# A change to a kernel

A Trainium2 kernel in raw Bass. Each change is traced through the code before it is run; then its result is given, and at the end why.

## The inputs

From the reference program:

~~~python
D_MODEL = 1024
BATCH = 1
SEQ = 512
DEPTH = 2
MEM_LEN = 256
EPS = 1e-6
ATTN_HEADS = 4
ATTN_HEAD_DIM = 64
ATTN_WIDTH = ATTN_HEADS * ATTN_HEAD_DIM
DILATED_PATTERNS = ((128, 1), (512, 4), (2048, 16))
WINDOW_BLOCK = 128
ROPE_THETA = 500000.0
ROPE_DIM = ATTN_HEAD_DIM // 4
CONV_GROUPS = 4
CONV_WIDTH = D_MODEL // 4
CONV_K = 3
GDN_HEADS = 4
GDN_HEAD_DIM = 128
GDN_WIDTH = GDN_HEADS * GDN_HEAD_DIM
GDN_CONV_K = 4
GDN_CHUNK = 64
MIX_WIDTH = ATTN_WIDTH + CONV_WIDTH + GDN_WIDTH
IN_SPLITS = (ATTN_WIDTH, ATTN_WIDTH, ATTN_WIDTH,
             CONV_WIDTH, CONV_WIDTH, CONV_WIDTH,
             GDN_WIDTH, GDN_WIDTH, GDN_WIDTH, GDN_HEADS, GDN_HEADS, GDN_WIDTH)
IN_WIDTH = 3 * ATTN_WIDTH + 3 * CONV_WIDTH + 4 * GDN_WIDTH + 2 * GDN_HEADS
XATTN_HEADS = 4
XATTN_HEAD_DIM = D_MODEL // XATTN_HEADS
XATTN_WIDTH = XATTN_HEADS * XATTN_HEAD_DIM
FFN_HIDDEN = -(-8 * D_MODEL // (3 * 256)) * 256
GRID_W = 64
CTX_LEN = 256
HEAD_DIM = 64
ROPE_THETA_2 = 10000.0
def setup_inputs(seed=0):
    out = dict(first_inputs(seed))
    for name, value in second_inputs(seed + 1).items():
        if name != "x":
            out[name + "_2"] = value
    return out
def setup_inputs(seed=0):
    import zlib
    import numpy as np
    out = dict(_drawn_inputs(seed))
    spreads = {}
    factors = {'gdn_norm': 3.819,
     'norm_xattn_pre': 2.991,
     'norm_xattn_post': 2.98,
     'norm_ffn_pre': 2.729,
     'norm_ffn_post': 3.915,
     'ctx_2': 8.0,
     'c_ctx_2': 3.63,
     'mod_b_2': 8.0,
     'norm_g_2': 8.0,
     'a_q_gain_2': 8.0,
     'a_k_gain_2': 8.0,
     'b_sink_2': 8.0,
     'c_dw_b_2': 60.599,
     'c_ln_g_2': 32.172,
     'c_ln_b_2': 64.0,
     'd_rpb_2': 169.419}
    for name, (base, spread) in spreads.items():
        noise = np.random.default_rng([zlib.crc32(name.encode()), seed]).standard_normal(out[name].shape)
        drawn = base * np.exp(spread * noise) if base else spread * noise
        out[name] = __import__('jax').numpy.asarray(drawn.astype(out[name].dtype))
    for name, factor in factors.items():
        out[name] = (out[name] * factor).astype(out[name].dtype)
    return out
~~~

## The kernel

This version passes the check below. Parts that the changes do not touch are left out, as marked.

~~~python
from contextlib import ExitStack
import numpy as np
import concourse.bass as bass
from concourse import mybir
P = 128
D = 1024
KC = D // P
S = 512
TT = S // P
M = 256
MT = M // P
DEPTH = 2
EPS = 1e-6
AH, AD = 4, 64
GH, GD = 4, 128
# ... lines 16 to 18 left out
FH = 2816
FC = FH // P
# ... lines 21 to 23 left out
CC = 4
# ... lines 25 to 27 left out
RAW, SPLIT = 3, 2
UNROLL = RAW * SPLIT
# ... lines 30 to 33 left out
def in_jobs():
    jobs = []
    for h in range(GH):
        jobs += [(f"gk{h}", GKK + P * h, P), (f"gq{h}", GQ + P * h, P), (f"gv{h}", GV + P * h, P)]
    jobs.insert(3, ("ab", GA, 2 * GH))
    for c in range(2):
        jobs += [(f"aq{c}", AQ + P * c, P), (f"ak{c}", AK + P * c, P), (f"av{c}", AV + P * c, P)]
    for c in range(2):
        jobs += [(f"cg{c}", CG + P * c, P), (f"cx{c}", CX + P * c, P), (f"cb{c}", CB + P * c, P)]
    jobs += [(f"gg{h}", GG + P * h, P) for h in range(GH)]
    return jobs
# ... lines 45 to 83 left out
def packed_weights(inputs):
# ... lines 85 to 91 left out
    tiles = blocks.reshape(-1, KC, P, P).transpose(0, 2, 1, 3)
# ... lines 93 to 126 left out
def packed_params(inputs):
    c = param_columns()
    out = np.zeros((P, c.n), np.float32)
    def put(name, a):
        at, width = c[name]
# ... lines 132 to 171 left out
def constants():
# ... lines 173 to 175 left out
    def put(name, a):
        at, width = c[name]
# ... lines 178 to 225 left out
class Book:
    def __init__(self, known=None):
        self.known = known
        self.marks, self.count, self.jobs, self.tiles = {}, {}, {}, 0
        self.uses, self.next_bank, self.held = [0] * BANKS, 0, set()
        self.sem = None
# ... lines 232 to 234 left out
    def done(self, name, *key, by=1):
        self.count[name] = self.count.get(name, 0) + by
        self.mark((name, *key), name, self.count[name])
        return self.sem(name), by
    def loaded(self, name, *key):
        return self.done(name, *key, by=16)
    def when(self, *event):
        name, value = self.known.marks[event] if self.known else ("start", 1)
        if name == "bank_free":
            n, use = self.known.jobs[value]
            name, value = f"bank_free{n}", use + 1
        return self.sem(name), value
    def claim(self, pe, banks, *key, hold=False):
        n = self.next_bank
        while n in self.held:
            n = (n + 1) % BANKS
        self.next_bank = (n + 1) % BANKS
        assert key not in self.jobs, key
        self.jobs[key] = n, self.uses[n]
        if self.uses[n]:
            pe.wait_ge(self.sem(f"bank_free{n}"), self.uses[n])
        self.uses[n] += 1
        if hold:
            self.held.add(n)
        return banks[n]
    def release(self, *key):
        self.held.discard(self.jobs[key][0])
    def filled(self, *key):
        return self.done("bank_filled", *key)
    def bank(self, eng, banks, *key):
        eng.wait_ge(*self.when("bank_filled", *key))
        return banks[self.known.jobs[key][0] if self.known else 0]
    def freed(self, *key, also=None):
        n = self.known.jobs[key][0] if self.known else 0
        if also:
            self.mark(also, "bank_free", key)
        return self.sem(f"bank_free{n}"), 1
    def tile_used(self, *key):
        self.tiles += 1
        if key:
            self.mark(("bank_filled", *key), "w_used", self.tiles)
        return self.sem("w_used"), 1
def build(nc, dram, out, book, stop=None):
    f32, f32r, i32 = mybir.dt.float32, mybir.dt.float32r, mybir.dt.int32
    ALU, ACT, AX = mybir.AluOpType, mybir.ActivationFunctionType, mybir.AxisListType
    done, loaded, when = book.done, book.loaded, book.when
# ... lines 281 to 283 left out
    def sem(name):
        if name not in sems:
            sems[name] = ctx.enter_context(nc.semaphore(name))
        return sems[name]
    book.sem = sem
    def sb(stack, name, shape, dt=f32):
        return stack.enter_context(nc.sbuf_tensor(name, shape, dt))
    with ctx:
        hT = sb(ctx, "hT", [P, KC, S])
        w_raw = sb(ctx, "w_raw", [P, RAW, KC * P])
        w_hi = sb(ctx, "w_hi", [P, SPLIT, KC * P], f32r)
# ... lines 295 to 298 left out
        rstd = sb(ctx, "rstd", [P, S])
        mod = sb(ctx, "mod", [P, DEPTH, 3 * KC, 2])
        mod_sum = sb(ctx, "mod_sum", [P, 2, P])
        mod_gain = sb(ctx, "mod_gain", [P, 2, KC])
        cond = sb(ctx, "cond", [P, KC, 2])
        col = sb(ctx, "col", [P, 256])
        with ExitStack() as a1:
            a_hi = sb(a1, "a_hi", [P, KC, S], f32r)
            a_lo = sb(a1, "a_lo", [P, KC, S], f32r)
# ... lines 308 to 312 left out
            mod_raw = sb(a1, "mod_raw", [P, 2, KC * P])
# ... lines 314 to 330 left out
        with ExitStack() as u1:
            g_qkv = sb(u1, "g_qkv", [P, 12, S])
            g_gate = sb(u1, "g_gate", [P, GH, S])
            with ExitStack() as u1a:
# ... lines 335 to 338 left out
                s_buf = sb(u1a, "s_buf", [P, 3, S])
# ... lines 340 to 355 left out
        with ExitStack() as u2:
# ... lines 357 to 359 left out
            y_x = sb(u2, "y_x", [P, KC, S])
# ... lines 361 to 392 left out
        banks = [ctx.enter_context(nc.psum_tensor(f"bank{i}", [P, 512], f32)) for i in range(BANKS)]
# ... lines 394 to 396 left out
        def G(name, c):
            return par[:, pc[name][0] + c:pc[name][0] + c + 1]
        def head(ap, h):
            return ap[:, P * h:P * h + P]
        ones, ident = C("ones"), C("ident")
        filled, freed = book.filled, book.freed
        def claim(pe, *key, hold=False):
            return book.claim(pe, banks, *key, hold=hold)
        def bank(eng, *key):
            return book.bank(eng, banks, *key)
        tiles = book.known.tiles if book.known else UNROLL * 2
        turns = tiles // UNROLL
        def load_tile(sp, t, slot, first):
            if not first:
                sp.wait_ge(sem("w_split"), t - (RAW - 1))
            sp.dma_start(w_raw[:, slot, :], dram["w_tiles"][t]).then_inc(sem(f"w_loaded{slot}"), 16)
        def load_weights(sp):
            for t in range(RAW):
                load_tile(sp, t, t, True)
            with sp.Fori(1, tiles // RAW, 1) as n:
                for s in range(RAW):
                    load_tile(sp, n * RAW + s, s, False)
            for t in range(RAW * (tiles // RAW), tiles):
                load_tile(sp, t, t % RAW, False)
        def wait_tile(eng, t, uses, raw, first):
# ... lines 422 to 460 stand in the diff
                pass
        def product_steps(pe, key, inputs, kc=KC, width=P, need=None):
            outs = [claim(pe, name, *key, hold=True) for name, _, _, _ in inputs]
            for k in range(kc):
                t, b = divmod(blocks[0], KC)
                if b == 0:
                    pe.wait_ge(sem("w_split"), t + 1)
                if need:
                    for event in need(k):
                        pe.wait_ge(*when(*event))
                wh = w_hi[:, t % SPLIT, b * P:b * P + width]
                wl = w_lo[:, t % SPLIT, b * P:b * P + width]
                for i, (name, hi, lo, n) in enumerate(inputs):
                    o = outs[i][:width, :n]
                    pe.matmul(o, wh, hi[:, k, :n], start=k == 0, stop=False)
                    pe.matmul(o, wh, lo[:, k, :n], start=False, stop=False)
                    mm = pe.matmul(o, wl, hi[:, k, :n], start=False, stop=k == kc - 1)
                    last = i == len(inputs) - 1
                    if k == kc - 1 and not last:
                        mm.then_inc(*filled(name, *key))
                if b == KC - 1:
                    mm.then_inc(*book.tile_used(*((name, *key) if k == kc - 1 else ())))
                elif k == kc - 1:
                    mm.then_inc(*filled(name, *key))
                blocks[0] += 1
                if k == kc - 1:
                    for name, _, _, _ in inputs:
                        book.release(name, *key)
                yield
# ... lines 490 to 494 left out
        def high_act(act, key, gain, src, hi, n, sources, c):
            act.wait_ge(*when(*sources(c)))
            act.activation(hi[:, c, :n], src[:, c, :n], ACT.Copy, scale=G(gain, c)).then_inc(*done("hi", *key, c))
        def squares_act(act, key, src, n, wait=None):
# ... lines 499 to 504 left out
        def rms_act(act, key, n, scale=1.0 / D):
            b = bank(act, "ssq", *key)
            act.activation(col[:, 0:n // P], b[:, 0:n // P], ACT.Sqrt, bias=C("eps"), scale=scale)\
               .then_inc(*freed("ssq", *key, also=("rms", *key)))
        def rstd_act(act, key, n):
            b = bank(act, "rstd", *key)
            act.activation(rstd[:, :n], b[:, :n], ACT.Copy).then_inc(*freed("rstd", *key, also=("rstd_in", *key)))
# ... lines 512 to 520 left out
        def spread_dve(dve, key, n):
            m = n // P
            dve.wait_ge(*when("rms", *key))
# ... lines 524 to 538 left out
        def post_norm_act(act, key, y, between=None, rms=True):
            for c in range(KC):
                if between:
                    between(c)
                b = bank(act, "y", *key, c)
                act.activation(y[:, c, :], b[:, :], ACT.Copy).then_inc(*freed("y", *key, c, also=("y_in", *key, c)))
                act.wait_ge(*when("y_in", *key, c))
                if c >= 2:
                    act.wait_ge(*when("sq_added", *key, c - 2))
                act.activation(sq[:, c % 2, :], y[:, c, :], ACT.Square).then_inc(*done("sq", *key, c))
            if rms:
                rms_act(act, key, S)
# ... lines 551 to 563 left out
        def post_scale_dve(dve, key, gain, y, b, c):
            dve.scalar_tensor_tensor(out=y[:, c, :], in0=y[:, c, :], scalar=G(gain, c), in1=b[:, :],
                                     op0=ALU.mult, op1=ALU.mult)\
               .then_inc(*(freed("rstd", *key, also=("y_normed", *key, c)) if c == KC - 1
# ... lines 568 to 576 left out
        def split_act(act, src, c, key, n=S, hi=None):
            act.activation((a_hi if hi is None else hi)[:, c, :n], src, ACT.Copy).then_inc(*done("hi", *key, c))
        def split_dve(dve, src, c, key, n=S, hi=None, lo=None):
# ... lines 580 to 585 left out
        def att_scores_pe(pe, key, u, unit):
            for i, (k0, nk, mms, _) in enumerate(unit["parts"]):
# ... lines 588 to 590 left out
                mm.then_inc(*filled("s", *key, u, i))
        def att_turn_pe(pe, key, u, unit, s):
            pe.wait_ge(*when("p", *key, u))
            c = 0
            for i, (k0, nk, _, _) in enumerate(unit["parts"]):
# ... lines 596 to 599 left out
                mm.then_inc(*filled("pt", *key, u, i))
        def att_values_pe(pe, key, units, us, pt, vt):
# ... lines 602 to 614 left out
            for o in range(len(vt(0, head_no))):
                b = claim(pe, "o", *key, us[-1], o)
                for n, kt in enumerate(order):
                    lo, hi = spans[kt]
                    v = vt(kt, head_no)[o]
                    mm = pe.matmul(b[:v.shape[-1], lo - base:hi - base], v, pt[:, kt, lo - base:hi - base],
                                   start=n == 0, stop=n == len(order) - 1, skip_group_check=True)
                mm.then_inc(*filled("o", *key, us[-1], o))
        def head_end(units, u):
# ... lines 624 to 630 stand in the diff
            pending = None
            for u in range(len(units) + ahead + 1):
# ... lines 633 to 639 stand in the diff
                v = u - ahead
                if 0 <= v < len(units):
                    att_turn_pe(pe, key, v, units[v], s)
                    if head_end(units, v):
                        pending = v
            if fill:
                for _ in fill:
# ... lines 647 to 653 stand in the diff
                if u >= ns:
                    dve.wait_ge(*when("bank_filled", "pt", *key, u - ns, len(units[u - ns]["parts"]) - 1))
                c = 0
                for i, (k0, nk, _, mask) in enumerate(parts):
                    b = bank(dve, "s", *key, u, i)
                    m = C("zero").broadcast_to([P, nk]) if mask is None else mask
                    if i:
                        dve.wait_ge(*when("s_in", *key, u, i - 1))
                    first = units[u]["sink"] if units[u].get("sink") is not None else -3.0e38
                    dve.tensor_tensor_reduce(s[:, u % ns, c:c + nk], b[:, :nk], m, 1.0,
                                             att_col(u, i - 1) if i else first, ALU.add, ALU.max,
                                             att_col(u, i))\
                       .then_inc(*freed("s", *key, u, i, also=("s_in", *key, u, i)))
                    c += nk
                dve.wait_ge(*when("s_in", *key, u, len(parts) - 1))
                if u >= 2:
                    dve.wait_ge(*when("p", *key, u - 2))
                dve.tensor_scalar(att_col(u, 2), att_col(u, len(parts) - 1), -1.0, None, ALU.mult)\
                   .then_inc(*done("max", *key, u))
            def divide(u):
                n = sum(nk for _, nk, _, _ in units[u]["parts"])
                dve.wait_ge(*when("exp", *key, u))
                if units[u].get("sink") is not None:
                    dve.tensor_tensor(att_col(u, 3), att_col(u, 3), att_col(u, 5), ALU.add)\
                       .then_inc(*done("sum_sink", *key, u))
                    dve.wait_ge(*when("sum_sink", *key, u))
                dve.reciprocal(att_col(u, 4), att_col(u, 3)).then_inc(*done("rsum", *key, u))
                dve.wait_ge(*when("rsum", *key, u))
                dve.tensor_scalar(s[:, u % ns, :n], s[:, u % ns, :n], att_col(u, 4), None, ALU.mult)\
                   .then_inc(*done("p", *key, u))
            for u in range(len(units) + 1):
                if u < len(units):
                    if before:
                        before(u)
# ... lines 688 to 693 stand in the diff
            for u in range(len(units) + ns):
                if u < len(units):
                    n = sum(nk for _, nk, _, _ in units[u]["parts"])
                    act.wait_ge(*when("max", *key, u))
                    if units[u].get("sink") is not None:
                        act.activation(att_col(u, 5), units[u]["sink"], ACT.Exp, bias=att_col(u, 2))\
                           .then_inc(*done("exp_sink", *key, u))
                    act.activation(s[:, u % ns, :n], s[:, u % ns, :n], ACT.Exp, bias=att_col(u, 2),
# ... lines 702 to 706 left out
                if 0 <= v < len(units):
                    unit = units[v]
                    for i, (k0, nk, _, _) in enumerate(unit["parts"]):
                        b = bank(act, "pt", *key, v, i)
                        base = units[group_of(units, v)[0]]["q0"]
                        q0 = unit["q0"] - base
                        act.activation(pt[:, k0 // P:(k0 + nk) // P, q0:q0 + P],
                                       b[:, :nk].rearrange("p (k q) -> p k q", q=P), ACT.Copy)\
                           .then_inc(*freed("pt", *key, v, i, also=("pt_in", *key, v, i)))
                    if head_end(units, v):
# ... lines 717 to 723 stand in the diff
        def conv_index(name):
            return int(name[2]) + {"gq": 0, "gk": 4, "gv": 8}[name[:2]]
        def att_units(l):
            units = []
            for h in range(AH):
                lo = AD * (h % 2)
                for t in range(TT):
                    q = a_qk[lo:lo + AD, 2 * (h // 2), P * t:P * t + P]
                    k = a_qk[lo:lo + AD, 2 * (h // 2) + 1, 0:P * (t + 1)]
                    units.append({"head": h, "group": h, "q0": P * t,
                                  "parts": [(0, P * (t + 1), [(q, k)], cmask[:, P * (TT - 1 - t):S])]})
            return units
        def in_product_pe(pe, l):
            for i, (name, _, width) in enumerate(JOBS):
                product(pe, (l,), [(name, a_hi, a_lo, S)], width=width,
                        need=inputs_ready(("mix", l)) if i == 0 else None)
                if i == 2:
# ... lines 741 to 752 stand in the diff
                    i = GDN.index(name)
                    x, y, w = pad[:, i % 2, :], acc[:, i % 2, :], conv_index(name) * GK
                    dve.tensor_tensor(x[:, GK - 1:GK - 1 + S], b[:, :], rstd[:, :], ALU.mult)\
                       .then_inc(*freed(name, l, also=("conv_in", l, i)))
# ... lines 757 to 759 left out
                    for j in range(GK):
                        tap = G(f"conv_gdn{l}", w + j)
# ... lines 762 to 771 left out
                elif kind in ("aq", "ak"):
                    c = int(name[2])
                    dve.scalar_tensor_tensor(out=a_qk[:, 2 * c + (kind == "ak"), :], in0=b[:, :],
                                             scalar=AD ** -0.5 if kind == "aq" else 1.0, in1=rstd[:, :],
                                             op0=ALU.mult, op1=ALU.mult)\
                       .then_inc(*freed(name, l, also=("qk_in", l, 2 * c + (kind == "ak"))))
                elif kind == "av":
                    dve.tensor_tensor(a_v[:, int(name[2]), :], b[:, :], rstd[:, :], ALU.mult)\
                       .then_inc(*freed(name, l, also=("av_in", l, int(name[2]))))
                elif kind in ("cg", "cx", "cb"):
                    j = ("cg", "cx", "cb").index(kind)
                    if j == 0 and name[2] == "1":
                        dve.wait_ge(*when("short", l, 0))
                    dve.tensor_tensor(cv_in[:, j, :], b[:, :], rstd[:, :], ALU.mult)\
# ... lines 786 to 794 stand in the diff
            dve.wait_ge(*when("silu", l, len(GDN) - 1))
            dve.tensor_tensor(x[:, GK - 1:GK - 1 + S], cv_in[:, 0, :], cv_in[:, 1, :], ALU.mult)\
               .then_inc(*done("short_in", l, c))
            dve.wait_ge(*when("short_in", l, c))
            for j in range(CK):
                tap = G(f"conv_short{l}", CK * c + j)
# ... lines 801 to 807 left out
            dve.wait_ge(*when("short_tap", l, c, CK - 1))
            dve.wait_ge(*when("cb", l, c))
            dve.tensor_tensor(tmp[:, 2 + c, :], cv_in[:, 2, :], y, ALU.mult).then_inc(*done("short", l, c))
        def in_product_act(act, l):
# ... lines 812 to 820 stand in the diff
                b = claim(pe, "swap", l, i)
                pe.matmul(b[:, :], C("rope1"), a_qk[:, i, :], start=True, stop=True).then_inc(*filled("swap", l, i))
            pe.wait_ge(*when("av_in", l, 0))
            pe.wait_ge(*when("av_in", l, 1))
            for g in range(2):
                b = claim(pe, "avt", l, g)
# ... lines 827 to 830 left out
                mm.then_inc(*filled("avt", l, g))
        def att_prep_dve(dve, l):
            dve.wait_ge(*when("rope_table", 1))
            for i in range(4):
# ... lines 835 to 841 left out
                dve.tensor_tensor(a_qk[:, i, :], a_qk[:, i, :], s_buf[:, i % 2, :], ALU.add)\
                   .then_inc(*done("roped", l, i))
            dve.wait_ge(*when("roped", l, 3))
        def att_prep_act(act, l):
            act.dma_start(cmask[:, :], dram["count_mask"]).then_inc(*loaded("cmask", l))
            for g in range(2):
                b = bank(act, "avt", l, g)
                act.activation(a_vt[:, 2 * g:2 * g + 2, :], b[:, :].rearrange("p (t n) -> p t n", t=2), ACT.Copy)\
                   .then_inc(*freed("avt", l, g, also=("avt_in", l, g)))
        def att_take_act(l):
            def take(act, u):
                h = u // TT
                b = bank(act, "o", "att", l, u, 0)
                act.activation(tmp[AD * (h % 2):AD * (h % 2) + AD, h // 2, :], b[0:AD, :], ACT.Copy)\
                   .then_inc(*freed("o", "att", l, u, 0, also=("att_out", l, h)))
            return take
        def ssq_pe(pe, key, n):
# ... lines 859 to 862 left out
            mm.then_inc(*filled("ssq", *key))
        def rstd_pe(pe, key, n):
            pe.wait_ge(*when("spread", *key))
            b = claim(pe, "rstd", *key)
            pe.matmul(b[:, :n], ones, spread[:, :n], start=True, stop=True).then_inc(*filled("rstd", *key))
# ... lines 868 to 880 left out
        def gdn_pe(pe, l):
            b = claim(pe, "l2", l)
            for i in range(2 * GH):
# ... lines 884 to 889 left out
                mm.then_inc(*(filled("l2", l) if i == 2 * GH - 1 else done("l2_mm", l, i)))
# ... lines 891 to 894 left out
            mm.then_inc(*filled("abt", l))
# ... lines 896 to 898 left out
            pe.matmul(b[:, NH:2 * NH], ones, cols(GL), start=True, stop=True).then_inc(*filled("decay", l))
            for n in range(TT):
                for w, name in enumerate(ROWS):
                    pe.wait_ge(*when("diag", l, n, w))
                    b = claim(pe, "row", l, n, w)
                    pe.matmul(b[:, :], ones, (spread if w % 2 == 0 else sqacc)[:, :], start=True, stop=True)\
                      .then_inc(*filled("row", l, n, w))
            for n in range(TT):
# ... lines 907 to 913 left out
                mm.then_inc(*filled("kk", l, n))
# ... lines 915 to 917 left out
                mm.then_inc(*filled("kq", l, n))
                for name, j in (("kt", 1), ("vt", 2)):
# ... lines 920 to 922 left out
                    mm.then_inc(*filled(name, l, n))
            for n in range(TT):
# ... lines 925 to 928 left out
                mm.then_inc(*filled("x1", l, n))
            for s in range(1, 7):
                for n in range(TT):
# ... lines 932 to 937 left out
                    mm.then_inc(*filled("y", l, s, n))
                for n in range(TT):
                    pe.wait_ge(*when("y_in", l, s, n))
                    pe.wait_ge(*when("xt", l, s - 1, n))
                    if s < 6:
# ... lines 943 to 946 left out
                        mm.then_inc(*filled("px", l, s, n))
# ... lines 948 to 951 left out
                    mm.then_inc(*filled("pxt", l, s, n))
            for n in range(TT):
                tok = slice(P * n, P * n + P)
                st = state[:, (n - 1) % 2, :]
                if n:
# ... lines 957 to 960 left out
                    mm.then_inc(*filled("ks", l, n))
# ... lines 962 to 969 left out
                mm.then_inc(*filled("vn", l, n))
# ... lines 971 to 1273 left out
        ROPED = ["ak", "bk"] + [f"{x}q{c}" for x in "ab" for c in range(CC)]
# ... lines 1275 to 1386 left out
        GATE_STEPS = KC
# ... lines 1388 to 1398 left out
        def even_gate_take_act(act, u):
            c, rest = divmod(u + 1, GATE_STEPS)
# ... lines 1401 to 1438 left out
        def odd_in_act(act):
            for name, _, _, with_ctx in OJ:
                c, kind = int(name[2]), name[:2]
# ... lines 1442 to 1558 left out
        def bias_dve(dve, h):
# ... lines 1560 to 1563 left out
            dve.tensor_tensor(x, x, col_mask[:, None, :].broadcast_to([P, ROWS15 - 1, GW]), ALU.add)\
               .then_inc(*done("bias", h))
            dve.wait_ge(*when("bias", h))
# ... lines 1567 to 1586 left out
        def second_pe(pe):
# ... lines 1588 to 1591 left out
            attention_pe(pe, ("even",), even_units(), e_s, e_pt, even_values,
                         need=[("e_roped", ROPED[-1]), ("e_kd", 1, 1, 1), ("e_vt_in", "bv", 1)],
                         fill=even_gate_steps(pe))
# ... lines 1595 to 1600 left out
            attention_pe(pe, ("odd",), odd_units(), d_s, d_pt,
                         lambda kt, h: [d_vt[:, kt, AD * h:AD * h + AD]],
                         need=[("d_vt_in", 5), ("dq", CC - 1), ("dk", CC - 1, "ctx")])
# ... lines 1604 to 1607 left out
        def second_act(act):
            act.wait_ge(*when("bank_filled", "y", "f_post", DEPTH - 1, KC - 1))
            act.dma_start(cT[:, :, :], dram["ctxT"]).then_inc(*loaded("c_in2"))
            act.dma_start(rope_t[:, :, :], dram["axial"]).then_inc(*loaded("axial"))
            act.dma_start(bmask[:, :], dram["band_mask"]).then_inc(*loaded("bmask"))
# ... lines 1613 to 1616 left out
            attention_act(act, ("even",), even_units(), e_s, e_pt, even_take(even_units()),
                          between=lambda u: even_gate_take_act(act, u))
# ... lines 1619 to 1626 left out
            act.dma_start(col_mask[:, :], dram["column_mask"]).then_inc(*loaded("col_mask"))
# ... lines 1628 to 1631 left out
            for c in range(KC):
                act.wait_ge(*when("out_ready", c))
                act.dma_start(out[:, c, :], hT[:, c, :]).then_inc(*loaded("out", c))
            act.wait_ge(*when("out", KC - 1))
        def second_dve(dve):
# ... lines 1637 to 1648 left out
            attention_dve(dve, ("odd",), odd_units(), d_s,
                          before=lambda u: bias_dve(dve, u // TT) if u % TT == 0 else None)
# ... lines 1651 to 1659 left out
            for c in range(KC):
                dve.scalar_tensor_tensor(out=hT[:, c, :], in0=hT[:, c, :], scalar=G("final_g", c), in1=b[:, :],
                                         op0=ALU.mult, op1=ALU.mult)\
                   .then_inc(*(freed("rstd", "final", also=("out_ready", c)) if c == KC - 1
# ... lines 1664 to 1671 left out
        def memory_product_pe(pe, l):
# ... lines 1673 to 1678 left out
            for g in range(4):
# ... lines 1680 to 1684 left out
                mm.then_inc(*filled("xvt", l, g))
        def memory_act(act, l):
            act.wait_ge(*when("vn_in", l, TT - 1))
            act.wait_ge(*when("bank_filled", "go", l, TT - 1))
            act.dma_start(m_in[:, :, :], dram["memT"]).then_inc(*loaded("m_in", l))
# ... lines 1690 to 1692 left out
        def memory_product_dve(dve, l):
# ... lines 1694 to 1696 left out
            for c in range(2 * KC):
                if c == 1:
                    spread_dve(dve, key, S)
                if c == 3:
                    post_apply_dve(dve, key, f"mix_post{l}", y_x)
                if c >= KC:
                    low_dve(dve, ("x", l), f"x_pre{l}", hT, a_hi, a_lo, S, c - KC)
                b = bank(dve, "kv", l, c)
                dve.tensor_tensor((xk if c < KC else xv)[:, c % KC, :], b[:, :M], rstd[:, :M], ALU.mult)\
                   .then_inc(*freed("kv", l, c, also=("kv_in", l, c)))
            sum_squares_dve(dve, ("x", l), S)
            spread_dve(dve, ("x", l), S)
# ... lines 1709 to 1717 stand in the diff
                    high_act(act, ("x", l), f"x_pre{l}", hT, a_hi, S, lambda c: ("h", "mix_post", l, c), c - KC)
            squares_act(act, ("x", l), lambda c: hT[:, c, :], S)
            memory_turn_act(act, l)
            rms_act(act, ("x", l), S)
            rstd_act(act, ("x", l), S)
        def memory_turn_act(act, l):
            for g in range(4):
                b = bank(act, "xvt", l, g)
                act.activation(xvt[:, g // 2, 4 * P * (g % 2):4 * P * (g % 2) + 4 * P], b[:, :], ACT.Copy)\
# ... lines 1727 to 1740 left out
        def x_take_act(l):
            def take(act, u):
                h = u // TT
                for o in range(2):
                    c = 2 * h + o
                    b = bank(act, "o", "x", l, u, o)
                    act.activation(tmp[:, c, :], b[:, :], ACT.Copy).then_inc(*freed("o", "x", l, u, o, also=("x_out", l, c)))
# ... lines 1748 to 1750 left out
        def ffn_pe(pe, l):
# ... lines 1752 to 1759 left out
            for c in range(KC):
                product(pe, ("f_post", l, c), [("y", f_hi, f_lo, S)], kc=FC,
                        need=inputs_ready(("hid", l)) if c == 0 else None)
# ... lines 1763 to 1787 left out
        def ffn_act(act, l):
            def silu(j):
                r = 4 * (j % 2)
                act.wait_ge(*when("gate_s", l, j))
                act.activation(tmp[:, r + 1, :], tmp[:, r, :], ACT.Silu).then_inc(*done("f_silu", l, j))
            def split(j):
                act.wait_ge(*when("hidden", l, j))
                split_act(act, tmp[:, 4 * (j % 2) + 3, :], j, ("hid", l), hi=f_hi)
            for j in range(FC):
                silu(j)
# ... lines 1798 to 1839 stand in the diff
        def rope_table_dve(dve):
            two_pi = 2 * np.pi
            part1 = 6.28125
            part2 = two_pi - part1
# ... lines 1844 to 1869 left out
        layers = range(DEPTH)
        stopped = stop is not None
        @block.tensor
        def _(pe):
            pe.wait_ge(*when("params", 1))
            pe.wait_ge(*when("cond"))
            for l in layers:
                in_product_pe(pe, l)
# ... lines 1878 to 1884 stand in the diff
                            need=inputs_ready(("out", l)) if c == 0 else None)
                    if c == 3:
                        ssq_pe(pe, ("mem", l), M)
# ... lines 1888 to 1891 left out
                attention_pe(pe, ("x", l), x_units(l), x_s, x_pt,
                             lambda kt, h: [xvt[:, kt, XD * h + P * o:XD * h + P * o + P] for o in range(2)],
                             need=[("xq_in", l, KC - 1), ("xvt_in", l, 3)])
                for c in range(KC):
                    product(pe, ("x_post", l, c), [("y", a_hi, a_lo, S)],
                            need=inputs_ready(("xo", l)) if c == 0 else None)
# ... lines 1898 to 1905 left out
        def _(sp):
            sp.dma_start(con[:, :], dram["consts"]).then_inc(*loaded("params", 0))
            sp.dma_start(par[:, :], dram["params"]).then_inc(*loaded("params", 1))
            load_weights(sp)
        @block.gpsimd
        def _(pool):
            split_weights(pool)
        @block.scalar
        def _(act):
            act.dma_start(pos[:, :], dram["positions"].broadcast_to([P, S])).then_inc(*loaded("pos"))
            act.dma_start(hT[:, :, :], dram["xT"]).then_inc(*loaded("h_in"))
            act.wait_ge(*when("params", 1))
            rope_table_act(act)
            act.activation(cond[:, :, :], par[:, pc["cond"][0]:pc["cond"][0] + 2 * KC].rearrange("p (k c) -> p k c", c=2),
                           ACT.Silu).then_inc(*done("cond"))
# ... lines 1921 to 1929 stand in the diff
                memory_product_act(act, l)
                attention_act(act, ("x", l), x_units(l), x_s, x_pt, x_take_act(l))
                post_norm_act(act, ("x_post", l), y_x)
                pre_norm_act(act, ("f", l), f"f_pre{l}", hT, a_hi, S, lambda c: ("h", "x_post", l, c))
                rstd_act(act, ("f", l), S)
                ffn_act(act, l)
                post_norm_act(act, ("f_post", l), tmp)
            if stopped:
                for c in range(KC):
                    act.wait_ge(*when("h", "f_post", DEPTH - 1, c))
                act.dma_start(out, hT[:, :, :]).then_inc(*loaded("out"))
# ... lines 1941 to 1944 left out
        def _(dve):
            rope_table_dve(dve)
            pre_norm_dve(dve, ("mix", 0), "mix_pre0", hT, a_hi, a_lo, S)
            for l in layers:
# ... lines 1949 to 1955 stand in the diff
                x_product_dve(dve, l)
                attention_dve(dve, ("x", l), x_units(l), x_s)
                for c in range(KC):
                    split_dve(dve, tmp[:, c, :], c, ("xo", l))
                between_layers_dve(dve, ("x_post", l), f"x_post{l}", y_x, ("f", l), f"f_pre{l}")
                ffn_dve(dve, l)
                between_layers_dve(dve, ("f_post", l), f"f_post{l}", tmp,
                                   ("mix", l + 1) if l + 1 < DEPTH else None, f"mix_pre{l + 1}")
# ... lines 1964 to 1971 left out
        "mod_tiles": np.ascontiguousarray(np.asarray(inputs["mod_w_2"]).reshape(DEPTH, KC, P, 3 * KC, P)
                                          .transpose(0, 3, 2, 1, 4).reshape(DEPTH, 3 * KC, P, KC * P)),
# ... lines 1974 to 1985 left out
def kernel(stop=None, **inputs):
# ... lines 1987 to 1990 left out
    def program(book):
        nc = bacc.Bacc("TRN2", target_bir_lowering=False, num_devices=1)
        dram = {name: nc.dram_tensor(name, a.shape, mybir.dt.from_np(a.dtype), kind="ExternalInput").ap()
# ... lines 1994 to 2003 left out
~~~

## The check

Each version is built for the chip and then run in the instruction-level simulator with its race detector on. The run must end, and the outputs must be finite and agree with the reference within bounds. A version can fail by a data race, a semaphore race, a deadlock, NaN or inf, wrong values, a read of memory that it has not written, or a refusal by the build. The simulator fills memory that was never written with NaN and refuses most reads of bytes that still belong to an earlier tile. The race detector takes semaphore waits and drains, with what follows from them, as order. Queue order serves between TensorE's matmuls and transposes, except in the row-tile case below; on another engine it does not order a compute instruction's write after an earlier compute instruction's read, whatever the distance. It also counts as data races, when nothing orders them, two engines on one PSUM bank and 32-partition quadrant, reads included; two matmuls from different row tiles of one tiling mode into one bank and quadrant; and two Pool instructions in which different Q7 cores both read or both write the same 16 partitions, the cores being counted from each operand's start partition. A wait on an engine's compute instruction covers its earlier compute instructions. Most reads of SBUF or PSUM bytes last written under another tensor's name are refused, padding included.

## Change 1, to the kernel above

~~~diff
--- before.py
+++ after.py
@@ -422,39 +422,39 @@
             eng.wait_ge(sem(f"w_loaded{raw}"), 16 * uses)
             if not first:
                 eng.wait_ge(sem("w_used"), t - (SPLIT - 1))
-        def split_tile(pool, t, uses, raw, slot, first, rounded=False):
-            if not rounded:
+        def split_tile(pool, t, uses, raw, slot, first, rounder, before):
+            if rounder == "gpsimd":
                 wait_tile(pool, t, uses, raw, first)
                 zero = C("zero").broadcast_to([P, KC * P])
                 nc.gpsimd.tensor_tensor(w_hi[:, slot, :], w_raw[:, raw, :], zero, ALU.add)\
-                  .then_inc(sem("w_rounded"), 1)
-            pool.wait_ge(sem("w_rounded"), t + 1)
+                  .then_inc(sem("w_rounded_gpsimd"), 1)
+            pool.wait_ge(sem(f"w_rounded_{rounder}"), t + 1 - before)
             nc.gpsimd.tensor_tensor(w_lo[:, slot, :], w_raw[:, raw, :], w_hi[:, slot, :].bitcast(f32),
                                     ALU.subtract).then_inc(sem("w_split"), 1)
-        def split_range(pool, start, end, rounded=False):
+        def split_range(pool, start, end, rounder, before):
             head_end, tail = min(-(-start // UNROLL) * UNROLL, end), end // UNROLL * UNROLL
             if start == 0:
                 head_end = UNROLL
-            for t in [*range(start, head_end)]:
-                split_tile(pool, t, t // RAW + 1, t % RAW, t % SPLIT, t < SPLIT, rounded)
+            for t in range(start, head_end):
+                split_tile(pool, t, t // RAW + 1, t % RAW, t % SPLIT, t < SPLIT, rounder, before)
             if head_end < tail:
                 with pool.Fori(head_end // UNROLL, tail // UNROLL, 1) as n:
                     for s in range(UNROLL):
-                        split_tile(pool, n * UNROLL + s, n * SPLIT + s // RAW + 1, s % RAW, s % SPLIT, False, rounded)
+                        split_tile(pool, n * UNROLL + s, n * SPLIT + s // RAW + 1, s % RAW, s % SPLIT, False, rounder, before)
             for t in range(max(head_end, tail), end):
-                split_tile(pool, t, t // RAW + 1, t % RAW, t % SPLIT, False, rounded)
+                split_tile(pool, t, t // RAW + 1, t % RAW, t % SPLIT, False, rounder, before)
         def split_weights(pool):
             pool.wait_ge(*when("params", 1))
             start = 0
             for l in range(DEPTH):
                 kv = first_tile("w_xkv", l)
-                split_range(pool, start, kv)
-                split_range(pool, kv, kv + 2 * KC, rounded=True)
+                split_range(pool, start, kv, "gpsimd", 2 * KC * l)
+                split_range(pool, kv, kv + 2 * KC, "scalar", kv - 2 * KC * l)
                 start = kv + 2 * KC
-            split_range(pool, start, max(tiles, start))
+            split_range(pool, start, max(tiles, start), "gpsimd", 2 * KC * DEPTH)
         def round_tile_act(act, t):
             wait_tile(act, t, t // RAW + 1, t % RAW, False)
-            act.activation(w_hi[:, t % SPLIT, :], w_raw[:, t % RAW, :], ACT.Copy).then_inc(sem("w_rounded"), 1)
+            act.activation(w_hi[:, t % SPLIT, :], w_raw[:, t % RAW, :], ACT.Copy).then_inc(sem("w_rounded_scalar"), 1)
         blocks = [0]
         def product(pe, *args, **options):
             for _ in product_steps(pe, *args, **options):
@@ -624,7 +624,7 @@
             return u == len(units) - 1 or units[u + 1]["group"] != units[u]["group"]
         def group_of(units, u):
             return [v for v in range(u + 1) if units[v]["group"] == units[u]["group"]]
-        def attention_pe(pe, key, units, s, pt, vt, need=(), fill=None):
+        def attention_pe(pe, key, units, s, pt, vt, need=(), fill=None, blocks_a_unit=1):
             for event in need:
                 pe.wait_ge(*when(*event))
             ahead = s.shape[1] - 1
@@ -633,7 +633,8 @@
                 if u < len(units):
                     att_scores_pe(pe, key, u, units[u])
                 if fill:
-                    next(fill, None)
+                    for _ in range(blocks_a_unit):
+                        next(fill, None)
                 if pending is not None:
                     att_values_pe(pe, key, units, group_of(units, pending), pt, vt)
                     pending = None
@@ -647,7 +648,7 @@
                     pass
         def att_col(u, i):
             return col[:, 16 + 8 * (u % 2) + i:17 + 8 * (u % 2) + i]
-        def attention_dve(dve, key, units, s, before=None):
+        def attention_dve(dve, key, units, s, before=None, between=None):
             ns = s.shape[1]
             def maxima(u):
                 parts = units[u]["parts"]
@@ -688,6 +689,8 @@
                     maxima(u)
                 if u:
                     divide(u - 1)
+                if between:
+                    between(u)
         def attention_act(act, key, units, s, pt, take, between=None):
             ns = s.shape[1]
             pending = None
@@ -717,7 +720,8 @@
                         pending = v
                 if between:
                     between(u)
-        JOBS = in_jobs()
+        JOBS = [job for job in in_jobs() if job[0][:2] != "gg"]
+        EARLY = (16, 19, 22, 24)
         GDN = [n for n, _, _ in JOBS if n[:2] in ("gk", "gq", "gv")]
         def g_index(name):
             return 3 * int(name[2]) + {"gq": 0, "gk": 1, "gv": 2}[name[:2]]
@@ -741,12 +745,15 @@
                     ssq_pe(pe, ("mix", l), S)
                 if i == 4:
                     rstd_pe(pe, ("mix", l), S)
+                for c, first in enumerate(EARLY):
+                    if i == min(first + 1, len(JOBS) - 1):
+                        modulation_sum_pe(pe, l, c)
         def in_product_dve(dve, l):
             for r in range(2):
                 dve.memset(pad[:, r, 0:GK - 1], 0.0).then_inc(*done("pad_zero", l, r))
             dve.wait_ge(*when("pad_zero", l, 1))
             dve.wait_ge(*when("rstd_in", "mix", l))
-            for name, _, width in JOBS:
+            for job, (name, _, width) in enumerate(JOBS):
                 b = bank(dve, name, l)
                 kind = name[:2]
                 if name in GDN:
@@ -786,9 +793,21 @@
                        .then_inc(*freed(name, l, also=(kind, l, int(name[2]))))
                     if kind == "cb":
                         short_conv_dve(dve, l, int(name[2]))
-                elif kind == "gg":
-                    dve.tensor_tensor(g_gate[:, int(name[2]), :], b[:, :], rstd[:, :], ALU.mult)\
-                       .then_inc(*freed(name, l, also=("gate_in", l, int(name[2]))))
+                if job in EARLY:
+                    modulation_sum_dve(dve, l, EARLY.index(job))
+        def gate_steps(pe, l):
+            for h in range(GH):
+                yield from product_steps(pe, (l,), [(f"gg{h}", a_hi, a_lo, S)])
+        def gate_take_dve(dve, l, u):
+            h, rest = divmod(u + 1, KC // 2)
+            if rest == 0 and 1 <= h <= GH:
+                b = bank(dve, f"gg{h - 1}", l)
+                dve.tensor_tensor(g_gate[:, h - 1, :], b[:, :], rstd[:, :], ALU.mult)\
+                   .then_inc(*freed(f"gg{h - 1}", l, also=("gate_in", l, h - 1)))
+        def gate_act(act, l):
+            for h in range(GH):
+                act.wait_ge(*when("gate_in", l, h))
+                act.activation(g_gate[:, h, :], g_gate[:, h, :], ACT.Silu).then_inc(*done("gate", l, h))
         def short_conv_dve(dve, l, c):
             x, y = pad[:, c, :], acc[:, c, :]
             dve.wait_ge(*when("cx", l, c))
@@ -812,9 +831,10 @@
             for i, name in enumerate(GDN):
                 act.wait_ge(*when("tap", l, i, GK - 1))
                 act.activation(g_qkv[:, g_index(name), :], acc[:, i % 2, :], ACT.Silu).then_inc(*done("silu", l, i))
-            for h in range(GH):
-                act.wait_ge(*when("gate_in", l, h))
-                act.activation(g_gate[:, h, :], g_gate[:, h, :], ACT.Silu).then_inc(*done("gate", l, h))
+            for c in range(len(EARLY)):
+                if c + 2 < len(EARLY):
+                    modulation_load_act(act, l, c + 2)
+                modulation_bias_act(act, l, c)
         def att_prep_pe(pe, l):
             for i in range(4):
                 pe.wait_ge(*when("qk_in", l, i))
@@ -1709,9 +1729,11 @@
         def memory_product_act(act, l):
             first = first_tile("w_xkv", l)
             key = ("mix_post", l)
-            post_norm_act(act, key, y_x, rms=False)
+            post_norm_act(act, key, y_x, rms=False,
+                          between=lambda c: round_tile_act(act, first) if c == KC - 1 else None)
             for c in range(2 * KC):
-                round_tile_act(act, first + c)
+                if c:
+                    round_tile_act(act, first + c)
                 if c == 1:
                     rms_act(act, key, S)
                 if c >= KC:
@@ -1798,42 +1820,51 @@
                 split(j)
                 modulation_act(act, l, j)
         def modulation_chunks(j):
-            return [c for c in range(3 * KC) if 2 + c * (FC - 4) // (3 * KC - 1) == j]
+            c = len(EARLY) + j - 1
+            return [c] if j >= 1 and c < 3 * KC else []
         def modulation_dve(dve, l, j):
             for c in modulation_chunks(j):
-                dve.wait_ge(*when(f"mod_in{c % 2}", l, c))
-                if c:
-                    dve.wait_ge(*when("bank_filled", "mod", l, c - 1))
-                for k in range(KC):
-                    w = mod_raw[:, c % 2, P * k:P * k + P]
-                    if k:
-                        dve.wait_ge(*when("mod_part", l, c, k - 1, 1))
-                    for i in range(2):
-                        if k == 0:
-                            op = dve.tensor_scalar(mod_sum[:, i, :], w, cond[:, k, i:i + 1], None, ALU.mult)
-                        else:
-                            op = dve.scalar_tensor_tensor(out=mod_sum[:, i, :], in0=w, scalar=cond[:, k, i:i + 1],
-                                                          in1=mod_sum[:, i, :], op0=ALU.mult, op1=ALU.add)
-                        op.then_inc(*done("mod_part", l, c, k, i))
+                modulation_sum_dve(dve, l, c)
+        def modulation_sum_dve(dve, l, c):
+            dve.wait_ge(*when(f"mod_in{c % 2}", l, c))
+            if c:
+                dve.wait_ge(*when("bank_filled", "mod", l, c - 1))
+            for k in range(KC):
+                w = mod_raw[:, c % 2, P * k:P * k + P]
+                if k:
+                    dve.wait_ge(*when("mod_part", l, c, k - 1, 1))
+                for i in range(2):
+                    if k == 0:
+                        op = dve.tensor_scalar(mod_sum[:, i, :], w, cond[:, k, i:i + 1], None, ALU.mult)
+                    else:
+                        op = dve.scalar_tensor_tensor(out=mod_sum[:, i, :], in0=w, scalar=cond[:, k, i:i + 1],
+                                                      in1=mod_sum[:, i, :], op0=ALU.mult, op1=ALU.add)
+                    op.then_inc(*done("mod_part", l, c, k, i))
         def modulation_pe(pe, l, j):
             for c in modulation_chunks(j):
-                pe.wait_ge(*when("mod_part", l, c, KC - 1, 1))
-                b = claim(pe, "mod", l, c)
-                for i in range(2):
-                    mm = pe.matmul(b[:, i:i + 1], mod_sum[:, i, :], ones[:, 0:1], start=True, stop=True)
-                mm.then_inc(*filled("mod", l, c))
+                modulation_sum_pe(pe, l, c)
+        def modulation_sum_pe(pe, l, c):
+            pe.wait_ge(*when("mod_part", l, c, KC - 1, 1))
+            b = claim(pe, "mod", l, c)
+            for i in range(2):
+                mm = pe.matmul(b[:, i:i + 1], mod_sum[:, i, :], ones[:, 0:1], start=True, stop=True)
+            mm.then_inc(*filled("mod", l, c))
         def modulation_take_act(act, l, j):
             for c in modulation_chunks(j):
-                b = bank(act, "mod", l, c)
-                act.activation(mod[:, l, c, :], b[:, 0:2], ACT.Identity, bias=G(f"mod_b{l}", c))\
-                   .then_inc(*freed("mod", l, c, also=("mod_out", l, c)))
+                modulation_bias_act(act, l, c)
+        def modulation_bias_act(act, l, c):
+            b = bank(act, "mod", l, c)
+            act.activation(mod[:, l, c, :], b[:, 0:2], ACT.Identity, bias=G(f"mod_b{l}", c))\
+               .then_inc(*freed("mod", l, c, also=("mod_out", l, c)))
+        def modulation_load_act(act, l, c):
+            if c >= 2:
+                act.wait_ge(*when("mod_part", l, c - 2, KC - 1, 1))
+            act.dma_start(mod_raw[:, c % 2, :], dram["mod_tiles"][l, c]).then_inc(*loaded(f"mod_in{c % 2}", l, c))
         def modulation_act(act, l, j):
-            if j == 2:
+            if j == 1:
                 act.wait_ge(*when("rstd_in", "f", l))
             for c in modulation_chunks(j):
-                if c >= 2:
-                    act.wait_ge(*when("mod_part", l, c - 2, KC - 1, 1))
-                act.dma_start(mod_raw[:, c % 2, :], dram["mod_tiles"][l, c]).then_inc(*loaded(f"mod_in{c % 2}", l, c))
+                modulation_load_act(act, l, c)
             modulation_take_act(act, l, j - 2)
             if j == FC - 1:
                 modulation_take_act(act, l, FC - 2)
@@ -1878,7 +1909,8 @@
                 att_prep_pe(pe, l)
                 attention_pe(pe, ("att", l), att_units(l), s_buf, p_t,
                              lambda kt, h: [a_vt[:, kt, AD * h:AD * h + AD]],
-                             need=[("roped", l, i) for i in range(4)] + [("avt_in", l, 1)])
+                             need=[("roped", l, i) for i in range(4)] + [("avt_in", l, 1)],
+                             fill=gate_steps(pe, l), blocks_a_unit=2)
                 gdn_pe(pe, l)
                 for c in range(KC):
                     product(pe, ("mix_post", l, c), [("y", a_hi, a_lo, S)],
@@ -1921,9 +1953,12 @@
             for l in layers:
                 pre_norm_act(act, ("mix", l), f"mix_pre{l}", hT, a_hi, S, h_before(l))
                 rstd_act(act, ("mix", l), S)
+                for c in range(2):
+                    modulation_load_act(act, l, c)
                 in_product_act(act, l)
                 att_prep_act(act, l)
                 attention_act(act, ("att", l), att_units(l), s_buf, p_t, att_take_act(l))
+                gate_act(act, l)
                 gdn_act(act, l)
                 memory_act(act, l)
                 memory_norm_act(act, l)
@@ -1949,7 +1984,7 @@
                 in_product_dve(dve, l)
                 att_prep_dve(dve, l)
                 dve.wait_ge(*when("cmask", l))
-                attention_dve(dve, ("att", l), att_units(l), s_buf)
+                attention_dve(dve, ("att", l), att_units(l), s_buf, between=lambda u: gate_take_dve(dve, l, u))
                 gdn_dve(dve, l)
                 pre_norm_dve(dve, ("mem", l), f"mem{l}", m_in, m_hi, m_lo, M)
                 memory_product_dve(dve, l)
~~~

### Trace

1. Hunks in diff order.
- Weight split: semaphore `w_rounded` becomes `w_rounded_gpsimd` and `w_rounded_scalar`, with an offset `before`. Touches `w_hi`, `w_lo`, `w_raw`.
- `attention_pe`: `blocks_a_unit` fill steps a unit.
- `attention_dve`: a `between` hook.
- `JOBS` drops the four `gg` jobs; `EARLY` is added.
- `in_product_pe` and `in_product_dve`: modulation chunks 0..3 enter; the `gg` branch leaves.
- `gate_steps`, `gate_take_dve`, `gate_act`: banks `gg0..3`, `g_gate`, `rstd`, `a_hi`, `a_lo`.
- `in_product_act`: gate Silu leaves; loads of chunks 2, 3 and four bias steps enter (`mod_raw`, `mod`).
- `memory_product_act`: the first rounding moves before the copy of y chunk 7.
- Modulation helpers are factored out; `modulation_chunks` is rewritten.
- Callers are wired up.

2. Rounding counts. Layer 0, t=0: the Pool increments its semaphore once and waits for 1-0. In the first kv range `before` = kv, so tile kv waits for scalar count 1 and tile kv+15 for 16. In layer 1, gpsimd tiles have 16 scalar tiles before them and wait for t+1-16. Layer 1's kv range uses kv-16, so its first tile waits for 17. The remainder uses 32. All counts are exact. Inside `Fori` the value is `n * UNROLL + s + 1 - before`, an affine form like the existing `t - (SPLIT - 1)`.

3. Does the earlier `round_tile_act(act, first)` write a live slot? It waits for `w_used` >= first-1, so tile first-2, the previous user of that slot, is done; that is mix_post c=6. PE needs no y copy of c=7 to reach it, and tile `first` loads once tile first-3 is split, which needs no ACT rounding. With one shared semaphore the ACT increment could have met the Pool's wait for tile first-1; with two names each has a single incrementing engine. The `if c:` guard keeps the rounding count at 16. Closed.

4. Weight stream order. `in_jobs` puts `gg` last, after `cb1`. PE now consumes `gg0..gg3` during attention, whose own matmuls take no tile, and `mix_post` follows. The order of tiles is unchanged; each product is 8 blocks, so `b == KC - 1` falls on k=7 and `tile_used` marks `bank_filled` for the gate.

5. Gate steps. `att_units` has 16 units and `s_buf` has 3 slots, so `ahead` is 2 and PE makes 19 trips of two steps: 38 calls for 32 steps. Gate 0 ends at u=3, gate 3 at u=15. On DVE `divmod(u + 1, 4)` gives (1,0) at u=3 and (4,0) at u=15; u=16 gives rest 1. All four are taken once.

6. Can the gate take deadlock? DVE at u=3 first does `maxima(3)`, needing s(3) (PE u=3, before the fill) and pt(0) (PE u=2), then `divide(2)`, needing exp(2), whose maximum came at DVE u=2. Then it waits for gg0, issued at PE u=3 before `att_turn_pe(1)`. Suppose that turn's claim gets gg0's bank just released: it waits for DVE u=3, which needs nothing later of PE. Middle case u=7: pt(4) is filled at PE u=6, o(3) is issued at PE u=6, exp(6) needs s(6), and its maximum came at DVE u=6. No cycle. Held banks are skipped by `while n in self.held`, leaving the others in rotation.

7. Operands of the delayed gates. `rstd` must stay that of the mix norm until gg3 is taken. Its writer is `rstd_act` on ACT, and the next printed call comes in the memory phase, after `gate_act` has waited for `gate_in` 3. That wait also covers all PE reads of `a_hi` and `a_lo`, so ACT writes in gdn or later follow them; DVE passes the gg3 take before `gdn_dve`. No printed line between overwrites them. `g_gate` lies in `u1`, not in the nested `u1a` with `s_buf`.

8. A removed wait. `in_product_act` used to wait for `gate_in` 3 before `att_prep_act` sends the DMA into `cmask`, thus covering DVE's earlier work. Now its last wait is `bank(act, "mod", l, 3)`. That matmul waits for `mod_part` of chunk 3, done by DVE after job 24 including `short_conv_dve` for c=1. So all of DVE's in-product work and PE's product 24 are still covered.

9. EARLY by hand. `JOBS` has 25 entries: 0..12 are GDN and `ab`, 13..18 attention, 19..24 convolution. DVE sums chunks 0..3 after jobs 16, 19, 22, 24; PE multiplies after 17, 20, 23 and min(25,24)=24. DVE's chunk 1 needs PE's chunk 0 (after 17), chunk 2 the one after 20, chunk 3 the one after 23. PE after 24 waits for DVE job 24, whose `cb1` bank is already filled. No cycle.

10. ACT's side. Chunks 0 and 1 are loaded with no wait before the Silus. Then come load 2 (needs sum 0, DVE job 16), bias 0, load 3 (needs sum 1, job 19), bias 1, bias 2, bias 3. DVE's sum 2 needs load 2, already issued. `short_conv_dve` needs the last GDN Silu, which precedes all this on ACT. Bank release by bias 0 depends only on DVE jobs up to 12 and PE 17.

11. `mod_raw` and `mod_sum` across layers. Layer 1's loads 0 and 1 overwrite slots last read by chunks 22 and 23 of layer 0. ACT took chunk 23's bias, whose bank followed the sum, before leaving `ffn_act`, so the order holds. DVE's chunk 0 skips the wait on the previous product, but it has waited for later PE banks. `cond` is read earlier than before; PE waits for `cond` before any product and DVE waits for those products.

12. Does anything share `mod_raw`'s bytes during the mix phase? It is allocated from `a1` beside `a_hi`, which is live then. Lines 308 to 312 and 314 to 330 are left out, so a nested overlap cannot be excluded. The old wait for `rstd_in` of "f" before the first load hints at ordering against something, but the printed lines show no sharing.

13. Later chunks. `c = len(EARLY) + j - 1` gives j=1 → 4, j=20 → 23: all 24 once. ACT takes j-2; at j=21 it takes 19 and then `FC - 2` = 20. Load of chunk j+3 waits for the sum of j+1, made by DVE's `modulation_dve` called with j-2 (or in the mix phase for chunks 2 and 3). The guard `j >= 1` rejects j=-2, -1 and 0, which would otherwise repeat chunks. The body of the caller in `ffn_pe` is left out; its per-j relation is unchanged.

14. Legality and space. The moved instructions keep their operand kinds: DVE reads one PSUM bank and `rstd` for the gate, and the mod matmuls write one PSUM bank each. GpSimd still touches SBUF only, which the Trainium skill's PSUM page requires. No buffer is added, and semaphores grow by one name.

15. Weighing. No fault follows from the printed lines. The riskiest new access is the load into `mod_raw` at the start of a layer, closed across layers by ACT's `bank(act, "mod", l, c)` for chunk 23; the remaining doubt is the unseen allocation around `mod_raw`, which would show as a race if it overlapped a mix buffer and nothing ordered the accesses. The expected result is a pass.

Verdict before the run: it passes the check (chance of passing: 83 in 100).

### Result

The version passed the check.

## Why change 1 passed

A near version failed with a semaphore race:

~~~text
SemaphoreRace: Activation (I-15379) increments semaphore 140:w_rounded from 37 to 38 and is not ordered after Pool (I-14669)'s wait for it >= 37, which can be met by Pool (I-14667) (incremented it to 37) and also by this update: on hardware the wait may pass after either.
~~~

From that version to this one:

~~~diff
--- before.py
+++ after.py
@@ -423,25 +423,25 @@
             if not first:
                 eng.wait_ge(sem("w_used"), t - (SPLIT - 1))
-        def split_tile(pool, t, uses, raw, slot, first, rounded=False):
-            if not rounded:
+        def split_tile(pool, t, uses, raw, slot, first, rounder, before):
+            if rounder == "gpsimd":
                 wait_tile(pool, t, uses, raw, first)
                 zero = C("zero").broadcast_to([P, KC * P])
                 nc.gpsimd.tensor_tensor(w_hi[:, slot, :], w_raw[:, raw, :], zero, ALU.add)\
-                  .then_inc(sem("w_rounded"), 1)
-            pool.wait_ge(sem("w_rounded"), t + 1)
+                  .then_inc(sem("w_rounded_gpsimd"), 1)
+            pool.wait_ge(sem(f"w_rounded_{rounder}"), t + 1 - before)
             nc.gpsimd.tensor_tensor(w_lo[:, slot, :], w_raw[:, raw, :], w_hi[:, slot, :].bitcast(f32),
                                     ALU.subtract).then_inc(sem("w_split"), 1)
-        def split_range(pool, start, end, rounded=False):
+        def split_range(pool, start, end, rounder, before):
             head_end, tail = min(-(-start // UNROLL) * UNROLL, end), end // UNROLL * UNROLL
             if start == 0:
                 head_end = UNROLL
-            for t in [*range(start, head_end)]:
-                split_tile(pool, t, t // RAW + 1, t % RAW, t % SPLIT, t < SPLIT, rounded)
+            for t in range(start, head_end):
+                split_tile(pool, t, t // RAW + 1, t % RAW, t % SPLIT, t < SPLIT, rounder, before)
             if head_end < tail:
                 with pool.Fori(head_end // UNROLL, tail // UNROLL, 1) as n:
                     for s in range(UNROLL):
-                        split_tile(pool, n * UNROLL + s, n * SPLIT + s // RAW + 1, s % RAW, s % SPLIT, False, rounded)
+                        split_tile(pool, n * UNROLL + s, n * SPLIT + s // RAW + 1, s % RAW, s % SPLIT, False, rounder, before)
             for t in range(max(head_end, tail), end):
-                split_tile(pool, t, t // RAW + 1, t % RAW, t % SPLIT, False, rounded)
+                split_tile(pool, t, t // RAW + 1, t % RAW, t % SPLIT, False, rounder, before)
         def split_weights(pool):
             pool.wait_ge(*when("params", 1))
@@ -449,11 +449,11 @@
             for l in range(DEPTH):
                 kv = first_tile("w_xkv", l)
-                split_range(pool, start, kv)
-                split_range(pool, kv, kv + 2 * KC, rounded=True)
+                split_range(pool, start, kv, "gpsimd", 2 * KC * l)
+                split_range(pool, kv, kv + 2 * KC, "scalar", kv - 2 * KC * l)
                 start = kv + 2 * KC
-            split_range(pool, start, max(tiles, start))
+            split_range(pool, start, max(tiles, start), "gpsimd", 2 * KC * DEPTH)
         def round_tile_act(act, t):
             wait_tile(act, t, t // RAW + 1, t % RAW, False)
-            act.activation(w_hi[:, t % SPLIT, :], w_raw[:, t % RAW, :], ACT.Copy).then_inc(sem("w_rounded"), 1)
+            act.activation(w_hi[:, t % SPLIT, :], w_raw[:, t % RAW, :], ACT.Copy).then_inc(sem("w_rounded_scalar"), 1)
         blocks = [0]
         def product(pe, *args, **options):
~~~

The change moves the rounding of the first `w_xkv` tile ahead of the copy of y chunk 7, through `between=lambda c: round_tile_act(act, first) if c == KC - 1 else None`. On ACT that rounding waits only for `w_loaded` and for `w_used` at `t - (SPLIT - 1)`, which is first-1: the tile two back is consumed. Nothing there orders ACT's increment after the Pool's own rounding of the preceding tile, or after the Pool's wait for that rounding; either order would do.

With one semaphore, that Pool wait is `pool.wait_ge(sem("w_rounded"), t + 1)`. The near version's message shows it: Pool I-14667 raises `w_rounded` to 37, Pool I-14669 waits for >= 37, and Activation I-15379 raises it from 37 to 38 with no order after that wait. On hardware the wait may be met by either update, so the subtract could read `w_hi` before the Pool's own rounding has landed. That 37 is the last Pool tile before a kv range follows from 38 being ACT's increment.

The new version gives each engine its own name, `sem("w_rounded_gpsimd")` and `sem("w_rounded_scalar")`, and rebases the wait as `t + 1 - before`. Each wait can then be met by one engine's increments only. The deciding rule, that a wait must not be satisfiable by an unordered second increment, comes from the message.

The trace in hindsight. The forecast was right. Step 3 decided it: it asked what the earlier ACT rounding could meet and named the Pool's wait for tile first-1, the pair the near version's message reports; step 2's waits (1, 16, 17) and its last offset (32) recount correctly.

The last sentence of step 10 is false: "Bank release by bias 0 depends only on DVE jobs up to 12 and PE 17". Bias 0 waits for the `mod` bank of chunk 0, whose matmul waits for `mod_part`, and DVE makes that sum after job 16, as step 9 says; load 2, ahead of bias 0 on ACT, waits for the same sum. The pass shows that no deadlock followed. Step 4's claim on the order of tiles holds: the `gg` tiles remain last of the in-projection and `mix_post` follows them.

Step 12 rested on left-out allocations around `mod_raw`, step 7 on unprinted lines between the mix norm and the memory phase, and step 13 on the left-out body of `ffn_pe`. The pass settles these for the simulator only; a chip was not run.

To carry over. When a change lets one engine's increment of a shared semaphore run earlier, check whether it can now meet another engine's wait meant for a different increment. If the semaphore is split by engine, recount every wait's offset.
